# A change to a kernel

A Trainium2 kernel in Tile. Each change is traced through the code before it is run; then its result is given, and at the end why.

## The inputs

From the reference program:

~~~python
D_MODEL = 1024
BATCH = 1
SEQ = 256
DEPTH = 2
CHUNK = 64
N_MEM = 256
EPS = 1e-6
ROPE_BASE = 10000.0
MAX_POS_OFFSET = 16384
RET_HEADS = 4
RET_DK = 96
RET_DV = 96
RET_QK = RET_HEADS * RET_DK
RET_VW = RET_HEADS * RET_DV
HG_HEADS = 4
HG_DK = 128
HG_DV = 96
HG_QK = HG_HEADS * HG_DK
HG_VW = HG_HEADS * HG_DV
LRU_WIDTH = 256
LRU_BLOCKS = 4
LRU_BW = LRU_WIDTH // LRU_BLOCKS
CONV_W = 4
LRU_C = 8.0
D_IN = 2 * RET_QK + 2 * RET_VW + 2 * HG_QK + 2 * HG_VW + 2 * LRU_WIDTH
D_MIX = RET_VW + HG_VW + LRU_WIDTH
X_HEADS = 4
X_HD = D_MODEL // X_HEADS
D_FF = 2816
kernel_name = "hymba_ret_hgrn2_rglru_macaron_encoder"
F32 = jnp.float32
~~~

The reference program's inputs, by name, type and shape:

~~~text
x: float32 [1, 256, 1024]
mem: float32 [1, 256, 1024]
positions: int32 [1, 256]
ffn1_norm_g: float32 [2, 1024]
ffn1_w1: float32 [2, 1024, 2816]
ffn1_w3: float32 [2, 1024, 2816]
ffn1_w2: float32 [2, 2816, 1024]
mix_norm_g: float32 [2, 1024]
w_in: float32 [2, 1024, 3840]
ret_gn_g: float32 [2, 384]
hg_lb_param: float32 [2, 512]
hg_norm_g: float32 [2, 384]
lru_conv_w: float32 [2, 4, 256]
lru_conv_b: float32 [2, 256]
lru_wa: float32 [2, 4, 64, 64]
lru_ba: float32 [2, 256]
lru_wx: float32 [2, 4, 64, 64]
lru_bx: float32 [2, 256]
lru_lambda: float32 [2, 256]
w_out: float32 [2, 1024, 1024]
xattn_norm_g: float32 [2, 1024]
xattn_mem_g: float32 [2, 1024]
xattn_wq: float32 [2, 1024, 1024]
xattn_wkv: float32 [2, 1024, 2048]
xattn_wo: float32 [2, 1024, 1024]
ffn2_norm_g: float32 [2, 1024]
ffn2_w1: float32 [2, 1024, 2816]
ffn2_w3: float32 [2, 1024, 2816]
ffn2_w2: float32 [2, 2816, 1024]
final_norm_g: float32 [1024]
~~~

## The kernel

This version passes the check below. Parts that the changes do not touch are left out, as marked.

~~~python
from contextlib import ExitStack
import concourse.bass as bass
import concourse.tile as tile
from concourse import mybir
from concourse._compat import with_exitstack
F32 = mybir.dt.float32
F32R = mybir.dt.float32r
I32 = mybir.dt.int32
AF = mybir.ActivationFunctionType
ALU = mybir.AluOpType
AX = mybir.AxisListType
P = 128
D = 1024
S = 256
KD = D // P
FF = 2816
KF = FF // P
DEPTH = 2
EPS = 1e-6
NH = 4
CW = 256
SPLIT_AHEAD = 3
LOAD_AHEAD = 5
RAW_BUFS = 4
PART_BUFS = 3
E_BUFS = 1
QE_BUFS = 1
C_ID = 0
C_DEC = C_ID + 128
C_SMK = C_DEC + 4 * 256
C_BMK = C_SMK + 192
C_INV = C_BMK + 128
C_COLS = C_INV + 48
PI_LOW = 3.1415925
TWO_PI_PARTS = (6.28125, 0.00193023681640625, 5.066394805908203e-06, 3.968374073792802e-09)
TWO_PI = 6.283185307179586
GELU_C = 0.7978845608028654
SILU = "silu_and_others"
LNEXP = "natural_log_exp_and_others"
NO_SYNC = mybir.DependencyInfo(mybir.DependencyClass.NoSync, mybir.DependencyReason.DATA)
class Weights:
    def __init__(self, tc, pool, specs):
        self.tc, nc = tc, tc.nc
        self.nc, self.pool, self.specs = nc, pool, specs
        self.raw, self.parts = {}, {}
        self.n_load = self.n_split = self.n_take = 0
    def _load(self):
        i = self.n_load
        self.n_load += 1
        ap, k0, nk, c0, _ = self.specs[i]
        t = self.pool.tile([P, 4, CW], F32, name="w_raw", tag="w_raw", bufs=RAW_BUFS)
        self.nc.sync.dma_start(
            out=t[:, 0:nk, :],
            in_=ap[k0 * P:(k0 + nk) * P, c0:c0 + CW].rearrange("(k p) c -> p k c", p=P),
        )
        self.raw[i] = t
    def _split(self):
        nc, i = self.nc, self.n_split
        self.n_split += 1
        nk = self.specs[i][2]
        t = self.raw.pop(i)
        hi = self.pool.tile([P, 4, CW], F32R, name="w_hi", tag="w_hi", bufs=PART_BUFS)
        lo = self.pool.tile([P, 4, CW], F32R, name="w_lo", tag="w_lo", bufs=PART_BUFS)
        nc.scalar.copy(hi[:, 0:nk, :], t[:, 0:nk, :])
        nc.vector.tensor_tensor(
            out=lo[:, 0:nk, :], in0=t[:, 0:nk, :], in1=hi[:, 0:nk, :].bitcast(F32), op=ALU.subtract
        )
        self.parts[i] = (hi, lo)
    def take(self, key):
        i = self.n_take
        self.n_take += 1
        assert self.specs[i][4] == key, (self.specs[i], key)
        with self.tc.high_priority():
            while self.n_load < min(i + LOAD_AHEAD, len(self.specs)):
                self._load()
            while self.n_split < min(i + SPLIT_AHEAD, len(self.specs)):
                self._split()
        return self.parts.pop(i)
IN_COLS = [1536, 1792, 2048, 2304, 2560, 2816, 0, 256, 512, 3328, 3584, 768, 1024, 1280, 3072]
def weight_specs(a):
    out = []
    def gemm(key, w, nk, cs):
        for c in cs:
            for k0 in range(0, nk, 4):
                out.append((w, k0, min(4, nk - k0), c, key))
    for l in range(DEPTH):
        for f in ("ffn1", "ffn2"):
            if f == "ffn2":
                gemm("in", a["w_in"][l], KD, IN_COLS)
                gemm("kv", a["xattn_wkv"][l], KD, range(0, 2 * D, CW))
                gemm("out", a["w_out"][l], KD, range(0, D, CW))
                gemm("q", a["xattn_wq"][l], KD, range(0, D, CW))
                gemm("o", a["xattn_wo"][l], KD, range(0, D, CW))
            for c in range(0, FF, CW):
                gemm("w1", a[f + "_w1"][l], KD, [c])
                gemm("w3", a[f + "_w3"][l], KD, [c])
            gemm("w2", a[f + "_w2"][l], KF, range(0, D, CW))
    return out
@with_exitstack
def trunk(ctx: ExitStack, tc: tile.TileContext, a: dict, out: bass.AP, stop=None, dbg=None):
    nc = tc.nc
    PSUM = bass.MemoryType.PSUM
    const = ctx.enter_context(tc.tile_pool(name="const", bufs=1))
    keep = ctx.enter_context(tc.tile_pool(name="keep", bufs=1))
    wp = ctx.enter_context(tc.tile_pool(name="wp", bufs=1))
    small = ctx.enter_context(tc.tile_pool(name="small", bufs=2))
    ps = ctx.enter_context(tc.tile_pool(name="ps", bufs=4, space=PSUM))
    class Bank:
        def __init__(self, tag, split=None):
            t = ps.tile([P, 512], F32, name=tag, tag=tag, bufs=4)
            self.ap = t if split is None else t.rearrange("p (u s) -> p u s", u=split)
            self.first = None
        def __getitem__(self, i):
            return self.ap[i]
        def mm(self, acc, lhsT, rhs, begin, stop):
            if begin and self.first is not None:
                with tc.issue_after(self.first.ins):
                    nc.tensor.matmul(acc, lhsT, rhs, start=False, stop=stop, skip_group_check=True)
                return
            i = nc.tensor.matmul(acc, lhsT, rhs, start=begin, stop=stop, skip_group_check=True)
            if begin:
                self.first = i
        def mm3(self, acc, lhs, rhs, begin, stop):
            (lh, ll), (rh, rl) = lhs, rhs
            self.mm(acc, lh, rh, begin, False)
            self.mm(acc, lh, rl, False, False)
            self.mm(acc, ll, rh, False, stop)
    class Act:
        def __init__(self):
            self.table = self.load = None
            self.since = []
        def __call__(self, table, **kw):
            if table != self.table:
                self.load, self.table = nc.scalar.preload_act_table_set(table), table
                for i in self.since:
                    tc.add_manual_dep(self.load.ins, i.ins.name, NO_SYNC, reason="table")
                self.since = []
            with tc.issue_after(self.load.ins):
                self.since.append(nc.scalar.activation(**kw))
    act = Act()
    def mm_bank(split=None):
        return Bank("mm", split)
    def aux_bank():
        return ps.tile([P, 512], F32, name="aux", tag="aux", bufs=4)
    start = ctx.enter_context(ExitStack())
    sp = start.enter_context(tc.tile_pool(name="start", bufs=1))
    x_tok = sp.tile([P, 2, D], F32, name="x_tok")
    cst = const.tile([P, C_COLS], F32, name="cst")
    g_rows = sp.tile([KD, P], F32, name="g_rows")
    with tc.high_priority():
        for t in range(2):
            nc.sync.dma_start(out=x_tok[:, t, :], in_=a["x"][0, t * P:(t + 1) * P, :])
        nc.scalar.dma_start(out=cst[:, 0:P], in_=a["c_cst"][:, 0:P])
        nc.scalar.dma_start(out=g_rows, in_=a["ffn1_norm_g"][0].rearrange("(k p) -> k p", p=P))
    ident = cst[:, C_ID:C_ID + P]
    decay = cst[:, C_DEC:C_DEC + 4 * 256].rearrange("p (h c) -> p h c", h=4)
    smask = cst[:, C_SMK:C_SMK + 192].rearrange("p (l t) -> p l t", l=6)
    bmask = cst[:, C_BMK:C_BMK + 128].rearrange("p (b t) -> p b t", b=4)
    invf = cst[:, C_INV:C_INV + 48]
    ones = const.tile([P, P], F32, name="ones")
    nc.vector.memset(ones, 1.0)
    mean_col = const.tile([P, 1], F32, name="mean_col")
    nc.vector.memset(mean_col, 1.0 / D)
    mhalf = const.tile([P, 8], F32, name="mhalf")
    nc.vector.memset(mhalf, -0.5)
    rows = [("ffn1_norm_g", 8), ("mix_norm_g", 8), ("xattn_norm_g", 8), ("xattn_mem_g", 8), ("ffn2_norm_g", 8),
            ("ret_gn_g", 3), ("hg_norm_g", 3), ("hg_lb_param", 4), ("lru_conv_w", 8),
            ("lru_conv_b", 2), ("lru_ba", 2), ("lru_bx", 2), ("lru_lambda", 2)]
    vec_off, n = {}, 0
    for name, k in rows:
        vec_off[name] = (n, k)
        n += k
    NV = n
    vec = [const.tile([P, NV], F32, name=f"vec{l}") for l in range(DEPTH)]
    vec_rows = [small.tile([NV, P], F32, name=f"vec_rows{l}", bufs=1) for l in range(DEPTH)]
    for l in range(DEPTH):
        for name, k in rows:
            src = a[name][l]
            if name == "lru_conv_w":
                src = src.rearrange("w (k p) -> (w k) p", p=P)
            else:
                src = src.rearrange("(k p) -> k p", p=P)
            o = vec_off[name][0]
            nc.gpsimd.dma_start(out=vec_rows[l][o:o + k, :], in_=src)
    def turn_vectors():
        for l in range(DEPTH):
            tp = aux_bank()
            nc.tensor.transpose(tp[:, 0:NV], vec_rows[l][:, :], ident[0:NV, 0:NV])
            nc.vector.tensor_copy(vec[l], tp[:, 0:NV])
    def col(l, name, i=None):
        o, k = vec_off[name]
        return vec[l][:, o:o + k] if i is None else vec[l][:, o + i:o + i + 1]
    xT = keep.tile([P, KD, S], F32, name="xT")
    W = Weights(tc, wp, weight_specs(a))
    def rsqrt_col(dst, src, n, scale=None):
        if scale is None:
            nc.vector.tensor_scalar(out=dst, in0=src, scalar1=EPS, scalar2=None, op0=ALU.add)
        else:
            nc.vector.tensor_scalar(out=dst, in0=src, scalar1=scale, scalar2=EPS, op0=ALU.mult, op1=ALU.add)
        nc.gpsimd.tensor_tensor(out=dst, in0=dst, in1=mhalf[:, 0:n], op=ALU.pow)
    def split(hi, lo, src, scale=None):
        if scale is None:
            nc.scalar.copy(hi, src)
            nc.vector.tensor_tensor(out=lo, in0=src, in1=hi.bitcast(F32), op=ALU.subtract)
        else:
            nc.scalar.activation(out=hi, in_=src, func=AF.Copy, scale=scale)
            nc.vector.scalar_tensor_tensor(
                out=lo, in0=src, scalar=scale, in1=hi.bitcast(F32), op0=ALU.mult, op1=ALU.subtract)
    def gemm_w(key, nk, x, accs):
        xh, xl = x
        for k0 in range(0, nk, 4):
            wh, wl = W.take(key)
            for m, (bank, acc) in enumerate(accs):
                for k in range(min(4, nk - k0)):
                    sl = slice(m * P, (m + 1) * P)
                    bank.mm3(acc, (wh[:, k, sl], wl[:, k, sl]), (xh[:, k0 + k, :], xl[:, k0 + k, :]),
                             k0 + k == 0, k0 + k == nk - 1)
            yield
    def gemm_x(key, nk, x, bank, begin=True):
        xh, xl = x
        for k0 in range(0, nk, 4):
            wh, wl = W.take(key)
            for t in range(2):
                for k in range(min(4, nk - k0)):
                    sl = slice(t * P, (t + 1) * P)
                    bank.mm3(bank[:, t, :], (xh[:, k0 + k, sl], xl[:, k0 + k, sl]), (wh[:, k, :], wl[:, k, :]),
                             begin and k0 + k == 0, k0 + k == nk - 1)
            yield
    def run(g):
        for _ in g:
            pass
    class Norm:
        def __init__(self, l, name, gains=None):
            self.gains = col(l, name) if gains is None else gains
            self.hi = keep.tile([P, KD, S], F32R, name="xn_hi", tag="xn_hi", bufs=1)
            self.lo = keep.tile([P, KD, S], F32R, name="xn_lo", tag="xn_lo", bufs=1)
            self.ssq = small.tile([P, S], F32, name="ssq", tag="ssq", bufs=2)
        def parts(self, j, xj):
            split(self.hi[:, j, :], self.lo[:, j, :], xj, self.gains[:, j:j + 1])
        def square(self, j, xj):
            if j == 0:
                nc.scalar.square(self.ssq, xj)
            else:
                sq = small.tile([P, S], F32, name="sq", tag="sq", bufs=2)
                nc.scalar.square(sq, xj)
                nc.vector.tensor_tensor(out=self.ssq, in0=self.ssq, in1=sq, op=ALU.add)
        def finish(self):
            pc = aux_bank()
            for t in range(2):
                nc.tensor.matmul(pc[:, t:t + 1], self.ssq[:, t * P:(t + 1) * P], mean_col, start=True, stop=True)
            self.rc = small.tile([P, 2], F32, name="r_col", tag="r_col", bufs=2)
            rsqrt_col(self.rc, pc[:, 0:2], 2)
            dg = small.tile([P, 2, P], F32, name="r_diag", tag="r_diag", bufs=1)
            for t in range(2):
                nc.vector.tensor_scalar(out=dg[:, t, :], in0=ident, scalar1=self.rc[:, t:t + 1], scalar2=None,
                                        op0=ALU.mult)
            pr = aux_bank()
            nc.tensor.matmul(pr[:, 0:S], ones, dg.rearrange("p t c -> p (t c)"), start=True, stop=True)
            self.R = small.tile([P, S], F32, name="R", tag="R", bufs=2)
            nc.scalar.copy(self.R, pr[:, 0:S])
        @property
        def x(self):
            return self.hi, self.lo
    def residual(key, nk, x, scale, nxt):
        for c in range(0, KD, 2):
            banks = [mm_bank(2) for _ in range(2)]
            yield from gemm_w(key, nk, x, [(b, b[:, 0, :]) for b in banks])
            for m in range(2):
                j = c + m
                nc.vector.scalar_tensor_tensor(out=xT[:, j, :], in0=banks[m][:, 0, :], scalar=scale, in1=xT[:, j, :],
                                               op0=ALU.mult, op1=ALU.add)
                nxt.parts(j, xT[:, j, :])
                nxt.square(j, xT[:, j, :])
        nxt.finish()
    def ffn(l, f, nrm, nxt, last=False, setup=None):
        with tc.tile_pool(name="ffn", bufs=2) as fp:
            gh = fp.tile([P, KF, S], F32R, name="g_hi", bufs=1)
            gl = fp.tile([P, KF, S], F32R, name="g_lo", bufs=1)
            if setup is not None:
                setup = setup(fp)
            for c in range(0, KF, 2):
                uv = [mm_bank(2) for _ in range(2)]
                for u, key in enumerate(("w1", "w3")):
                    run(gemm_w(key, KD, nrm.x, [(b, b[:, u, :]) for b in uv]))
                for m in range(2):
                    t = fp.tile([P, 2, S], F32, name="f_t", bufs=2)
                    nc.vector.tensor_tensor(out=t, in0=uv[m].ap, in1=nrm.R[:, None, :].to_broadcast([P, 2, S]),
                                            op=ALU.mult)
                    s = fp.tile([P, S], F32, name="f_s", bufs=2)
                    act(SILU, out=s, in_=t[:, 0, :], func=AF.Silu)
                    nc.vector.tensor_tensor(out=s, in0=s, in1=t[:, 1, :], op=ALU.mult)
                    split(gh[:, c + m, :], gl[:, c + m, :], s)
                if setup is not None:
                    next(setup, None)
            if not last:
                run(residual("w2", KF, (gh, gl), 0.5, nxt))
            else:
                final((gh, gl), fp)
    def final(g, fp):
        fg = fp.tile([P, D], F32, name="fg", bufs=1)
        nc.gpsimd.dma_start(out=fg, in_=a["final_norm_g"][None, :].to_broadcast([P, D]))
        y = fp.tile([P, 2, D], F32, name="y", bufs=1)
        ss = fp.tile([P, 2, 4], F32, name="fss", bufs=1)
        i2 = fp.tile([P, P], F32, name="i2", bufs=1)
        nc.vector.tensor_scalar(out=i2, in0=ident, scalar1=2.0, scalar2=None, op0=ALU.mult)
        for c in range(4):
            bank = mm_bank(2)
# ... lines 308 to 312 left out
            for t in range(2):
                sq = small.tile([P, S], F32, name="sq", tag="sq", bufs=2)
# ... lines 315 to 317 left out
        rc = fp.tile([P, 2], F32, name="frc", bufs=1)
        nc.vector.tensor_reduce(out=rc, in_=ss, axis=AX.X, op=ALU.add)
        rsqrt_col(rc, rc, 2, scale=1.0 / D)
        for c in range(2):
            cs = slice(c * 512, (c + 1) * 512)
            nc.vector.tensor_scalar(out=y[:, 0, cs], in0=y[:, 0, cs], scalar1=rc[:, 0:1], scalar2=None, op0=ALU.mult)
            nc.sync.dma_start(out=out[0, 0:P, cs], in_=y[:, 0, cs])
            nc.scalar.activation(out=y[:, 1, cs], in_=y[:, 1, cs], func=AF.Copy, scale=rc[:, 1:2])
            nc.scalar.dma_start(out=out[0, P:S, cs], in_=y[:, 1, cs])
    def setup_angles(sp):
        pos_i = sp.tile([P, 2], I32, name="pos_i", bufs=1)
        nc.gpsimd.dma_start(out=pos_i, in_=a["positions"][0].rearrange("(t p) -> p t", p=P))
        nc.gpsimd.dma_start(out=cst[:, P:C_COLS], in_=a["c_cst"][:, P:C_COLS])
        pos = sp.tile([P, 2], F32, name="pos", bufs=1)
        nc.vector.tensor_copy(pos, pos_i)
        ang = sp.tile([P, 2, 48], F32, name="ang", bufs=1)
        for t in range(2):
            nc.vector.tensor_scalar(out=ang[:, t, :], in0=invf, scalar1=pos[:, t:t + 1], scalar2=None, op0=ALU.mult)
        kf = sp.tile([P, 2, 48], F32, name="kf", bufs=1)
        magic = 12582912.0
        nc.vector.tensor_scalar(out=kf, in0=ang, scalar1=1.0 / TWO_PI, scalar2=None, op0=ALU.mult)
        nc.vector.tensor_scalar(out=kf, in0=kf, scalar1=magic, scalar2=None, op0=ALU.add)
        nc.vector.tensor_scalar(out=kf, in0=kf, scalar1=magic, scalar2=None, op0=ALU.subtract)
        for part in TWO_PI_PARTS:
            nc.vector.scalar_tensor_tensor(out=ang, in0=kf, scalar=-part, in1=ang, op0=ALU.mult, op1=ALU.add)
        nc.vector.tensor_scalar(out=ang, in0=ang, scalar1=PI_LOW, scalar2=-PI_LOW, op0=ALU.min, op1=ALU.max)
        act(SILU, out=sin, in_=ang, func=AF.Sin)
        act(SILU, out=kf, in_=ang, func=AF.Sin, scale=0.5)
        nc.vector.tensor_tensor(out=kf, in0=kf, in1=kf, op=ALU.mult)
        nc.vector.tensor_scalar(out=cos, in0=kf, scalar1=-2.0, scalar2=1.0, op0=ALU.mult, op1=ALU.add)
    def setup_gates():
        def sm(shape, name):
            return small.tile(shape, F32, name=name, bufs=1)
# ... lines 351 to 361 left out
        for l in range(DEPTH):
            nc.vector.tensor_copy(lam[:, l, :], col(l, "lru_lambda"))
            nc.vector.tensor_scalar(out=ngb[:, l, :], in0=vec[l][:, vec_off["lru_ba"][0]:vec_off["lru_ba"][0] + 4],
                                    scalar1=-1.0, scalar2=None, op0=ALU.mult)
        nc.scalar.activation(out=q, in_=lam, func=AF.Abs)
        act(LNEXP, out=q, in_=q, func=AF.Exp, scale=-1.0)
        nc.vector.tensor_scalar(out=z, in0=q, scalar1=2.0, scalar2=None, op0=ALU.add)
        nc.vector.reciprocal(z, z)
# ... lines 370 to 380 left out
    def setup_mem(l, sp):
        m = sp.tile([P, 2, D], F32, name="m_tok", bufs=1)
        ms = sp.tile([P, 2], F32, name="m_ss", bufs=1)
        for t in range(2):
            nc.gpsimd.dma_start(out=m[:, t, :], in_=a["mem"][0, t * P:(t + 1) * P, :])
        yield
        yield
        for t in range(2):
            sq = sp.tile([P, D], F32, name="m_sq", bufs=1)
            nc.scalar.activation(out=sq, in_=m[:, t, :], func=AF.Square, accum_out=ms[:, t:t + 1])
        rsqrt_col(ms, ms, 2, scale=1.0 / D)
        for t in range(2):
            nc.vector.tensor_scalar(out=m[:, t, :], in0=m[:, t, :], scalar1=ms[:, t:t + 1], scalar2=None, op0=ALU.mult)
        yield
        for j in range(KD):
            tp = aux_bank()
            for t in range(2):
                nc.tensor.transpose(tp[:, t * P:(t + 1) * P], m[:, t, j * P:(j + 1) * P], ident)
            split(mem_h[:, j, :], mem_l[:, j, :], tp[:, 0:S], col(l, "xattn_mem_g", j))
            if j % 2:
                yield
    cos = const.tile([P, 2, 48], F32, name="cos")
    sin = const.tile([P, 2, 48], F32, name="sin")
    lb1 = const.tile([P, 4], F32, name="lb1")
    oml1 = const.tile([P, 4], F32, name="oml1")
    la = const.tile([P, 2, 2], F32, name="la")
    na = const.tile([P, 2, 2], F32, name="na")
    ngb = const.tile([P, 2, 4], F32, name="ngb")
    chunk0 = const.tile([P, S], F32, name="chunk0")
    nc.gpsimd.memset(chunk0, 1.0)
    nc.gpsimd.memset(chunk0[:, 0:S:64], 0.0)
    mem_h = keep.tile([P, KD, S], F32R, name="mem_h")
    mem_l = keep.tile([P, KD, S], F32R, name="mem_l")
    half64 = []
    for i in range(4):
        z = const.tile([P, 192], F32, name=f"half64_{i}")
        nc.gpsimd.memset(z, 0.0)
        half64.append(z)
    def mixer(l, nrm, nxt, kvp):
        with tc.tile_pool(name="mix", bufs=8) as mp:
            R, rc = nrm.R, nrm.rc
            mh = mp.tile([P, KD, S], F32R, name="mix_hi", bufs=1)
            ml = mp.tile([P, KD, S], F32R, name="mix_lo", bufs=1)
            def tokens_out(tok, j, gain):
                for i in range(3):
                    tp = aux_bank()
                    for t in range(2):
                        nc.tensor.transpose(tp[:, t * P:(t + 1) * P], tok[:, t, i * P:(i + 1) * P], ident)
                    split(mh[:, j + i, :], ml[:, j + i, :], tp[:, 0:S], col(l, gain, i))
            def w_pair(dst, j):
                bank = mm_bank(2)
                yield from gemm_w("in", KD, nrm.x, [(bank, bank[:, 0, :]), (bank, bank[:, 1, :])])
                with tc.high_priority():
                    nc.vector.tensor_tensor(out=dst[:, j:j + 2, :], in0=bank.ap,
                                            in1=R[:, None, :].to_broadcast([P, 2, S]), op=ALU.mult)
            def log_sigmoid(v, **kw):
                act(LNEXP, out=v, in_=kw.get("src", v), func=AF.Exp, scale=-1.0, bias=kw.get("bias", 0.0))
                act(LNEXP, out=v, in_=v, func=AF.Ln, bias=1.0)
            hf = mp.tile([P, 4, S], F32, name="hf", tag="t4")
            hk = mp.tile([P, 4, S], F32, name="hk", tag="t4")
            hq = mp.tile([P, 4, S], F32, name="hq", tag="t4")
# ... lines 442 to 459 left out
            rqk = [mp.tile([P, 768], F32, name="rqk", tag="t4") for _ in range(2)]
            rv = mp.tile([P, 2, 384], F32, name="rv", bufs=1)
            rg = mp.tile([P, 2, 384], F32, name="rg", bufs=1)
            hi = mp.tile([P, 2, 384], F32, name="hi", bufs=1)
            hg = mp.tile([P, 2, 384], F32, name="hg", bufs=1)
# ... lines 465 to 467 left out
            def x_cols(c):
                acc = mm_bank(2)
                run(gemm_x("in", KD, nrm.x, acc))
                with tc.high_priority():
                    for dst, d0, s0, n in dest[c]:
                        for t in range(2):
                            o = dst[t][:, d0:d0 + n] if dst is rqk else dst[:, t, d0:d0 + n]
                            nc.scalar.activation(out=o, in_=acc[:, t, s0:s0 + n], func=AF.Copy, scale=rc[:, t:t + 1])
            O_h = mp.tile([P, 2, 384], F32, name="oh", tag="t4")
            hg_E, hg_q = {}, {}
            def hgrn_decay(h):
                G = mp.tile([P, S], F32, name="G", tag="t1", bufs=2)
                nc.vector.tensor_tensor_scan(out=G, data0=chunk0, data1=hf[:, h, :], initial=0.0,
                                             op0=ALU.mult, op1=ALU.subtract if neg else ALU.add)
                E = mp.tile([P, 8, S], F32, name="E", tag="E", bufs=E_BUFS)
# ... lines 483 to 511 left out
                qe = mp.tile([P, 6, S], F32, name="qe", tag="qe", bufs=QE_BUFS)
# ... lines 513 to 516 left out
            def hgrn(h, t):
# ... lines 518 to 533 left out
                m = mp.tile([P, 6, 32], F32, name="hm", tag="hm", bufs=2)
                nc.vector.tensor_tensor(out=m, in0=sb, in1=smask, op=ALU.mult)
                r = mp.tile([P, 32], F32, name="hr", tag="hr", bufs=2)
                nc.vector.tensor_reduce(out=r, in_=m.rearrange("p l t -> p t l"), axis=AX.X, op=ALU.add)
                s = mp.tile([P, P], F32, name="hs", tag="hs", bufs=3)
# ... lines 539 to 543 left out
                if t:
                    po.mm(po[:, 0, :], E[:, 7, 0:P], E[:, 7, P:S], True, True)
                    sx = mp.tile([P, P], F32, name="hs", tag="hs", bufs=3)
# ... lines 547 to 551 left out
            def head_norm(o, gate, center):
                for t in range(2):
                    o4 = o[:, t, :].rearrange("p (h e) -> p h e", h=4)
                    st = small.tile([P, 4], F32, name="st", tag="st", bufs=4)
# ... lines 556 to 560 left out
                    sq = mp.tile([P, 2, S], F32, name="sq", tag="t2", bufs=3)
                    sq = sq.rearrange("p a b -> p (a b)")[:, 0:384]
                    nc.scalar.square(sq, o[:, t, :])
                    st = small.tile([P, 4], F32, name="st", tag="st", bufs=4)
# ... lines 565 to 569 left out
            lru = [mp.tile([P, 4, S], F32, name="lru", tag="t4") for _ in range(3)]
# ... lines 571 to 589 left out
            def tanh_and_silu():
                for j in range(2):
                    act(SILU, out=gt[:, j, :], in_=gr[:, j, :], func=AF.Tanh, scale=na[:, l, j:j + 1])
                u = mp.tile([P, 2, S], F32, name="gelu", tag="t2", bufs=3)
                nc.scalar.square(u, lg)
                nc.vector.tensor_scalar(out=u, in0=u, scalar1=GELU_C * 0.044715, scalar2=GELU_C, op0=ALU.mult, op1=ALU.add)
                nc.vector.tensor_tensor(out=u, in0=u, in1=lg, op=ALU.mult)
                act(SILU, out=u, in_=u, func=AF.Tanh)
                nc.vector.scalar_tensor_tensor(out=lg, in0=u, scalar=1.0, in1=lg, op0=ALU.add, op1=ALU.mult)
                for g in (hg, rg):
                    act(SILU, out=g, in_=g, func=AF.Silu)
# ... lines 601 to 613 left out
            qT = mp.tile([96, 4, S], F32, name="qT", tag="t4")
            kT = mp.tile([96, 4, S], F32, name="kT", tag="t4")
            def rope():
                for t in range(2):
# ... lines 618 to 621 left out
                    ro = mp.tile([P, 768], F32, name="ro", tag="t4")
                    r8 = ro.rearrange("p (h e) -> p h e", h=8)
                    tm = [mp.tile([P, 8, 48], F32, name="tm", tag="t2", bufs=3) for _ in range(2)]
# ... lines 625 to 636 left out
            def hgrn_head(h):
                hgrn(h, 0)
                hgrn(h, 1)
            O_r = mp.tile([P, 2, 384], F32, name="or", tag="t4")
            def ret(h):
# ... lines 642 to 644 left out
                s = mp.tile([P, 384], F32, name="rs", tag="rs", bufs=2)
# ... lines 646 to 655 left out
            k_mem = kvp.tile([P, KD, S], F32, name="k_mem")
            v_mem = kvp.tile([P, 2, D], F32, name="v_mem")
            def keys(c):
                bank = mm_bank(2)
                run(gemm_w("kv", KD, (mem_h, mem_l), [(bank, bank[:, 0, :]), (bank, bank[:, 1, :])]))
                with tc.high_priority():
                    nc.scalar.copy(k_mem[:, c:c + 2, :], bank.ap)
            def values(c):
                bank = mm_bank(2)
                run(gemm_x("kv", KD, (mem_h, mem_l), bank))
                with tc.high_priority():
                    nc.scalar.copy(v_mem[:, :, c * CW:(c + 1) * CW], bank.ap)
# ... lines 668 to 703 left out
    def attention(l, nrm, nxt, k_mem, v_mem):
        with tc.tile_pool(name="att", bufs=1) as ap:
            oh = ap.tile([P, KD, S], F32R, name="o_hi")
            ol = ap.tile([P, KD, S], F32R, name="o_lo")
            r16 = small.tile([P, 2], F32, name="r16", tag="r16", bufs=2)
            nc.vector.tensor_scalar(out=r16, in0=nrm.rc, scalar1=1.0 / 16, scalar2=None, op0=ALU.mult)
            for h in range(NH):
                bank = mm_bank(2)
                run(gemm_w("q", KD, nrm.x, [(bank, bank[:, 0, :]), (bank, bank[:, 1, :])]))
                qh = ap.tile([P, 2, S], F32R, name="q_hi", bufs=2)
                ql = ap.tile([P, 2, S], F32R, name="q_lo", bufs=2)
                split(qh, ql, bank.ap)
                kh = ap.tile([P, 2, S], F32R, name="k_hi", bufs=2)
                kl = ap.tile([P, 2, S], F32R, name="k_lo", bufs=2)
                split(kh, kl, k_mem[:, 2 * h:2 * h + 2, :])
                vh = ap.tile([P, 2, S], F32R, name="v_hi", bufs=2)
                vl = ap.tile([P, 2, S], F32R, name="v_lo", bufs=2)
# ... lines 721 to 727 left out
                nb = small.tile([P, 2], F32, name="nb", tag="nb", bufs=2)
                nc.vector.tensor_reduce(out=nb, in_=sc.ap, axis=AX.X, op=ALU.max, negate=True)
                nc.vector.tensor_tensor(out=nb, in0=nb, in1=r16, op=ALU.mult)
                p = ap.tile([P, 2, S], F32, name="p", bufs=2)
                sm = small.tile([P, 2], F32, name="sm", tag="sm", bufs=2)
# ... lines 733 to 743 left out
                ph = ap.tile([P, 2, S], F32R, name="p_hi", bufs=2)
                pl = ap.tile([P, 2, S], F32R, name="p_lo", bufs=2)
                split(ph, pl, tp)
                po = Bank("aux", 2)
                for e in range(2):
                    es = slice(e * P, (e + 1) * P)
                    for m in range(2):
                        po.mm3(po[:, e, :], (vh[:, m, es], vl[:, m, es]), (ph[:, m, :], pl[:, m, :]), m == 0, m == 1)
                split(oh[:, 2 * h:2 * h + 2, :], ol[:, 2 * h:2 * h + 2, :], po.ap)
            run(residual("o", KD, (oh, ol), 1.0, nxt))
    tp = aux_bank()
    nc.tensor.transpose(tp[:, 0:KD], g_rows, ident[0:KD, 0:KD])
    g0 = const.tile([P, KD], F32, name="g0")
    nc.vector.tensor_copy(g0, tp[:, 0:KD])
    nrm = Norm(0, "ffn1_norm_g", g0)
    xb = [Bank("aux", 2) for _ in range(4)]
    for t in range(2):
        for j in range(KD):
            nc.tensor.transpose(xb[j // 2][:, j % 2, t * P:(t + 1) * P], x_tok[:, t, j * P:(j + 1) * P], ident)
    for j in range(KD):
        nrm.parts(j, xb[j // 2][:, j % 2, :])
    for j in range(0, KD, 2):
        nc.vector.tensor_copy(xT[:, j:j + 2, :], xb[j // 2].ap)
        nrm.square(j, xT[:, j, :])
        nrm.square(j + 1, xT[:, j + 1, :])
    nrm.finish()
    def dump():
        nc.sync.dma_start(out=out[0].rearrange("(p j) s -> p j s", p=P), in_=xT.rearrange("p (a b) s -> p a (b s)", b=4))
    start.close()
    gates_w = []
    def setup(l):
        def steps(sp):
            gw = keep.tile([P, 2, 2, P], F32, name="gw", tag="gw", bufs=1)
            gates_w.append(gw)
            yield
            yield
            if l == 0:
                setup_angles(sp)
            yield
            nc.gpsimd.memset(gw, 0.0)
            for i, w in enumerate(("lru_wa", "lru_wx")):
                for q in range(2):
                    qs = slice(64 * q, 64 * q + 64)
                    nc.gpsimd.dma_start(out=gw[qs, i, :, qs], in_=a[w][l].rearrange("(b q) c d -> q c b d", q=2)[q])
            if l == 0:
                yield
                turn_vectors()
            yield from setup_mem(l, sp)
        return steps
    for l in range(DEPTH):
        nxt = Norm(l, "mix_norm_g")
        if stop != "mix":
            ffn(l, "ffn1", nrm, nxt, setup=setup(l))
            nrm = nxt
        if stop == "ffn":
            return dump()
        with tc.tile_pool(name="kvp", bufs=1) as kvp:
            nxt = Norm(l, "xattn_norm_g")
            k = mixer(l, nrm, nxt, kvp)
            if stop == "mix":
                return dump()
            nrm = nxt
            nxt = Norm(l, "ffn2_norm_g")
            attention(l, nrm, nxt, *k)
            if stop == "att":
                return dump()
            nrm = nxt
        last = l == DEPTH - 1
        nxt = None if last else Norm(l + 1, "ffn1_norm_g")
        ffn(l, "ffn2", nrm, nxt, last)
        nrm = nxt
_INS = ["x", "mem", "positions", "ffn1_norm_g", "ffn1_w1", "ffn1_w3", "ffn1_w2", "mix_norm_g", "w_in",
        "ret_gn_g", "hg_lb_param", "hg_norm_g", "lru_conv_w", "lru_conv_b", "lru_wa", "lru_ba", "lru_wx",
        "lru_bx", "lru_lambda", "w_out", "xattn_norm_g", "xattn_mem_g", "xattn_wq", "xattn_wkv", "xattn_wo",
        "ffn2_norm_g", "ffn2_w1", "ffn2_w3", "ffn2_w2", "final_norm_g"]
_OUTS = [((1, S, D), "float32")]
_INV_FREQ = [
# ... lines 821 to 826 left out
    0.000215443477, 0.00017782794, 0.000146779916, 0.000121152756]
def _constants():
    import numpy as np
    cst = np.zeros((P, C_COLS), np.float32)
    cst[:, C_ID:C_ID + P] = np.eye(P)
    p = np.arange(P)
    dec = np.zeros((P, 4, 256))
    for h in range(4):
        lg = np.log1p(-2.0 ** (-5.0 - h))
        for b, (j0, t0) in enumerate(((0, 0), (0, 128))):
            j, t = (j0 + p)[:, None], (t0 + p)[None, :]
            same = j // 64 == t // 64
            dist = np.where(same, np.abs(t - j), t - j)
            ok = same | (j // 64 < t // 64)
            dec[:, h, b * 128:(b + 1) * 128] = np.where(ok, np.exp(lg * np.where(ok, dist, 0)), 0.0) * 96 ** -0.5
    cst[:, C_DEC:C_DEC + 4 * 256] = dec.reshape(P, -1)
    jj, tt = (p % 32)[:, None], np.arange(32)[None, :]
    smk = np.zeros((P, 6, 32))
    for i, b in enumerate((16, 8, 4, 2, 1)):
        smk[:, i] = (jj // (2 * b) == tt // (2 * b)) & (jj // b != tt // b)
    smk[:, 5] = jj == tt
    cst[:, C_SMK:C_SMK + 192] = smk.reshape(P, -1)
    cst[:, C_BMK:C_BMK + 128] = (p[:, None] // 32 == np.arange(P)[None, :] // 32)
    cst[:, C_INV:C_INV + 48] = np.array(_INV_FREQ, np.float32)[None, :]
    return cst
def kernel(**inputs):
    import numpy as _np
    import concourse.bacc as _bacc
    import concourse.tile as _tile
    from concourse import mybir as _mybir
    from concourse.bass_utils import run_bass_kernel_spmd as _run
    nc = _bacc.Bacc("TRN2", target_bir_lowering=False, num_devices=1)
    src = {name: _np.ascontiguousarray(inputs[name]) for name in _INS}
    src["c_cst"] = _constants()
    arrays, args = {}, {}
    for name, arr in src.items():
        arrays[f"in_{name}_dram"] = arr
        args[name] = nc.dram_tensor(f"in_{name}_dram", arr.shape, _mybir.dt.from_np(arr.dtype),
                                    kind="ExternalInput").ap()
    shape, dtype = _OUTS[0]
    o = nc.dram_tensor("out_0_dram", shape, _mybir.dt.from_np(_np.dtype(dtype)), kind="ExternalOutput").ap()
    with _tile.TileContext(nc) as tc:
        trunk(tc, args, o)
    r = _run(nc, [arrays], core_ids=[0])
    return r.results[0]["out_0_dram"]
~~~

## The check

Each version is built for the chip and then run in the instruction-level simulator with its race detector on. The run must end, and the outputs must be finite and agree with the reference within bounds. A version can fail by a data race, a semaphore race, a deadlock, NaN or inf, wrong values, a read of memory that it has not written, or a refusal by the build. The simulator fills memory that was never written with NaN and refuses most reads of bytes that still belong to an earlier tile. Tile gives a tile its slot at its first write; tiles of one tag take their slots in the order in which the code first writes them, while other ready work may be reordered; a deadlock over slots is found when the kernel is built.

## Change 1, to the kernel above

~~~diff
--- before.py
+++ after.py
@@ -1,3 +1,4 @@
+from collections import namedtuple
 from contextlib import ExitStack
 import concourse.bass as bass
 import concourse.tile as tile
@@ -39,25 +40,24 @@
 LNEXP = "natural_log_exp_and_others"
 NO_SYNC = mybir.DependencyInfo(mybir.DependencyClass.NoSync, mybir.DependencyReason.DATA)
 class Weights:
-    def __init__(self, tc, pool, specs):
-        self.tc, nc = tc, tc.nc
-        self.nc, self.pool, self.specs = nc, pool, specs
+    def __init__(self, tc, pool, flat, pieces):
+        self.tc, self.nc, self.pool = tc, tc.nc, pool
+        self.flat, self.pieces = flat, pieces
         self.raw, self.parts = {}, {}
-        self.n_load = self.n_split = self.n_take = 0
+        self.n_load = self.n_split = self.n_take = self.off = 0
     def _load(self):
         i = self.n_load
         self.n_load += 1
-        ap, k0, nk, c0, _ = self.specs[i]
-        t = self.pool.tile([P, 4, CW], F32, name="w_raw", tag="w_raw", bufs=RAW_BUFS)
+        n = self.pieces[i].nk * CW
+        t = self.pool.tile([P, 4 * CW], F32, name="w_raw", tag="w_raw", bufs=RAW_BUFS)
         self.nc.sync.dma_start(
-            out=t[:, 0:nk, :],
-            in_=ap[k0 * P:(k0 + nk) * P, c0:c0 + CW].rearrange("(k p) c -> p k c", p=P),
-        )
-        self.raw[i] = t
+            out=t[:, 0:n], in_=self.flat[self.off:self.off + P * n].rearrange("(p c) -> p c", p=P))
+        self.off += P * n
+        self.raw[i] = t.rearrange("p (k c) -> p k c", k=4)
     def _split(self):
         nc, i = self.nc, self.n_split
         self.n_split += 1
-        nk = self.specs[i][2]
+        nk = self.pieces[i].nk
         t = self.raw.pop(i)
         hi = self.pool.tile([P, 4, CW], F32R, name="w_hi", tag="w_hi", bufs=PART_BUFS)
         lo = self.pool.tile([P, 4, CW], F32R, name="w_lo", tag="w_lo", bufs=PART_BUFS)
@@ -69,33 +69,38 @@
     def take(self, key):
         i = self.n_take
         self.n_take += 1
-        assert self.specs[i][4] == key, (self.specs[i], key)
+        assert self.pieces[i].key == key, (self.pieces[i], key)
         with self.tc.high_priority():
-            while self.n_load < min(i + LOAD_AHEAD, len(self.specs)):
+            while self.n_load < min(i + LOAD_AHEAD, len(self.pieces)):
                 self._load()
-            while self.n_split < min(i + SPLIT_AHEAD, len(self.specs)):
+            while self.n_split < min(i + SPLIT_AHEAD, len(self.pieces)):
                 self._split()
         return self.parts.pop(i)
 IN_COLS = [1536, 1792, 2048, 2304, 2560, 2816, 0, 256, 512, 3328, 3584, 768, 1024, 1280, 3072]
-def weight_specs(a):
+Piece = namedtuple("Piece", "key name l k0 nk c0")
+def weight_pieces():
     out = []
-    def gemm(key, w, nk, cs):
+    def gemm(key, name, l, nk, cs):
         for c in cs:
             for k0 in range(0, nk, 4):
-                out.append((w, k0, min(4, nk - k0), c, key))
+                out.append(Piece(key, name, l, k0, min(4, nk - k0), c))
     for l in range(DEPTH):
         for f in ("ffn1", "ffn2"):
             if f == "ffn2":
-                gemm("in", a["w_in"][l], KD, IN_COLS)
-                gemm("kv", a["xattn_wkv"][l], KD, range(0, 2 * D, CW))
-                gemm("out", a["w_out"][l], KD, range(0, D, CW))
-                gemm("q", a["xattn_wq"][l], KD, range(0, D, CW))
-                gemm("o", a["xattn_wo"][l], KD, range(0, D, CW))
+                gemm("in", "w_in", l, KD, IN_COLS)
+                gemm("kv", "xattn_wkv", l, KD, range(0, 2 * D, CW))
+                gemm("out", "w_out", l, KD, range(0, D, CW))
+                gemm("q", "xattn_wq", l, KD, range(0, D, CW))
+                gemm("o", "xattn_wo", l, KD, range(0, D, CW))
             for c in range(0, FF, CW):
-                gemm("w1", a[f + "_w1"][l], KD, [c])
-                gemm("w3", a[f + "_w3"][l], KD, [c])
-            gemm("w2", a[f + "_w2"][l], KF, range(0, D, CW))
+                gemm("w1", f + "_w1", l, KD, [c])
+                gemm("w3", f + "_w3", l, KD, [c])
+            gemm("w2", f + "_w2", l, KF, range(0, D, CW))
     return out
+VECTORS = [("ffn1_norm_g", 8), ("mix_norm_g", 8), ("xattn_norm_g", 8), ("xattn_mem_g", 8), ("ffn2_norm_g", 8),
+           ("ret_gn_g", 3), ("hg_norm_g", 3), ("hg_lb_param", 4), ("lru_conv_w", 8),
+           ("lru_conv_b", 2), ("lru_ba", 2), ("lru_bx", 2), ("lru_lambda", 2)]
+NV = sum(k for _, k in VECTORS)
 @with_exitstack
 def trunk(ctx: ExitStack, tc: tile.TileContext, a: dict, out: bass.AP, stop=None, dbg=None):
     nc = tc.nc
@@ -142,16 +147,14 @@
         return Bank("mm", split)
     def aux_bank():
         return ps.tile([P, 512], F32, name="aux", tag="aux", bufs=4)
-    start = ctx.enter_context(ExitStack())
-    sp = start.enter_context(tc.tile_pool(name="start", bufs=1))
-    x_tok = sp.tile([P, 2, D], F32, name="x_tok")
+    xT = keep.tile([P, KD, S], F32, name="xT")
     cst = const.tile([P, C_COLS], F32, name="cst")
-    g_rows = sp.tile([KD, P], F32, name="g_rows")
+    vec = const.tile([P, DEPTH, NV], F32, name="vec")
     with tc.high_priority():
-        for t in range(2):
-            nc.sync.dma_start(out=x_tok[:, t, :], in_=a["x"][0, t * P:(t + 1) * P, :])
+        for j in (0, 4):
+            nc.sync.dma_start(out=xT[:, j:j + 4, :], in_=a["x_t"][:, j:j + 4, :])
+        nc.scalar.dma_start(out=vec, in_=a["vectors"])
         nc.scalar.dma_start(out=cst[:, 0:P], in_=a["c_cst"][:, 0:P])
-        nc.scalar.dma_start(out=g_rows, in_=a["ffn1_norm_g"][0].rearrange("(k p) -> k p", p=P))
     ident = cst[:, C_ID:C_ID + P]
     decay = cst[:, C_DEC:C_DEC + 4 * 256].rearrange("p (h c) -> p h c", h=4)
     smask = cst[:, C_SMK:C_SMK + 192].rearrange("p (l t) -> p l t", l=6)
@@ -163,35 +166,14 @@
     nc.vector.memset(mean_col, 1.0 / D)
     mhalf = const.tile([P, 8], F32, name="mhalf")
     nc.vector.memset(mhalf, -0.5)
-    rows = [("ffn1_norm_g", 8), ("mix_norm_g", 8), ("xattn_norm_g", 8), ("xattn_mem_g", 8), ("ffn2_norm_g", 8),
-            ("ret_gn_g", 3), ("hg_norm_g", 3), ("hg_lb_param", 4), ("lru_conv_w", 8),
-            ("lru_conv_b", 2), ("lru_ba", 2), ("lru_bx", 2), ("lru_lambda", 2)]
     vec_off, n = {}, 0
-    for name, k in rows:
+    for name, k in VECTORS:
         vec_off[name] = (n, k)
         n += k
-    NV = n
-    vec = [const.tile([P, NV], F32, name=f"vec{l}") for l in range(DEPTH)]
-    vec_rows = [small.tile([NV, P], F32, name=f"vec_rows{l}", bufs=1) for l in range(DEPTH)]
-    for l in range(DEPTH):
-        for name, k in rows:
-            src = a[name][l]
-            if name == "lru_conv_w":
-                src = src.rearrange("w (k p) -> (w k) p", p=P)
-            else:
-                src = src.rearrange("(k p) -> k p", p=P)
-            o = vec_off[name][0]
-            nc.gpsimd.dma_start(out=vec_rows[l][o:o + k, :], in_=src)
-    def turn_vectors():
-        for l in range(DEPTH):
-            tp = aux_bank()
-            nc.tensor.transpose(tp[:, 0:NV], vec_rows[l][:, :], ident[0:NV, 0:NV])
-            nc.vector.tensor_copy(vec[l], tp[:, 0:NV])
     def col(l, name, i=None):
         o, k = vec_off[name]
-        return vec[l][:, o:o + k] if i is None else vec[l][:, o + i:o + i + 1]
-    xT = keep.tile([P, KD, S], F32, name="xT")
-    W = Weights(tc, wp, weight_specs(a))
+        return vec[:, l, o:o + k] if i is None else vec[:, l, o + i:o + i + 1]
+    W = Weights(tc, wp, a["weights"], weight_pieces())
     def rsqrt_col(dst, src, n, scale=None):
         if scale is None:
             nc.vector.tensor_scalar(out=dst, in0=src, scalar1=EPS, scalar2=None, op0=ALU.add)
@@ -230,10 +212,11 @@
         for _ in g:
             pass
     class Norm:
-        def __init__(self, l, name, gains=None):
-            self.gains = col(l, name) if gains is None else gains
-            self.hi = keep.tile([P, KD, S], F32R, name="xn_hi", tag="xn_hi", bufs=1)
-            self.lo = keep.tile([P, KD, S], F32R, name="xn_lo", tag="xn_lo", bufs=1)
+        def __init__(self, l, name, mem=False):
+            self.gains = col(l, name)
+            if not mem:
+                self.hi = keep.tile([P, KD, S], F32R, name="xn_hi", tag="xn_hi", bufs=1)
+                self.lo = keep.tile([P, KD, S], F32R, name="xn_lo", tag="xn_lo", bufs=1)
             self.ssq = small.tile([P, S], F32, name="ssq", tag="ssq", bufs=2)
         def parts(self, j, xj):
             split(self.hi[:, j, :], self.lo[:, j, :], xj, self.gains[:, j:j + 1])
@@ -244,7 +227,7 @@
                 sq = small.tile([P, S], F32, name="sq", tag="sq", bufs=2)
                 nc.scalar.square(sq, xj)
                 nc.vector.tensor_tensor(out=self.ssq, in0=self.ssq, in1=sq, op=ALU.add)
-        def finish(self):
+        def finish(self, R=None):
             pc = aux_bank()
             for t in range(2):
                 nc.tensor.matmul(pc[:, t:t + 1], self.ssq[:, t * P:(t + 1) * P], mean_col, start=True, stop=True)
@@ -256,7 +239,7 @@
                                         op0=ALU.mult)
             pr = aux_bank()
             nc.tensor.matmul(pr[:, 0:S], ones, dg.rearrange("p t c -> p (t c)"), start=True, stop=True)
-            self.R = small.tile([P, S], F32, name="R", tag="R", bufs=2)
+            self.R = small.tile([P, S], F32, name="R", tag="R", bufs=2) if R is None else R
             nc.scalar.copy(self.R, pr[:, 0:S])
         @property
         def x(self):
@@ -326,7 +309,7 @@
             nc.scalar.dma_start(out=out[0, P:S, cs], in_=y[:, 1, cs])
     def setup_angles(sp):
         pos_i = sp.tile([P, 2], I32, name="pos_i", bufs=1)
-        nc.gpsimd.dma_start(out=pos_i, in_=a["positions"][0].rearrange("(t p) -> p t", p=P))
+        nc.gpsimd.dma_start(out=pos_i, in_=a["pos"])
         nc.gpsimd.dma_start(out=cst[:, P:C_COLS], in_=a["c_cst"][:, P:C_COLS])
         pos = sp.tile([P, 2], F32, name="pos", bufs=1)
         nc.vector.tensor_copy(pos, pos_i)
@@ -361,7 +344,7 @@
         lam, q, z, h = (sm([P, 2, 2], "sp_" + n) for n in "lqzh")
         for l in range(DEPTH):
             nc.vector.tensor_copy(lam[:, l, :], col(l, "lru_lambda"))
-            nc.vector.tensor_scalar(out=ngb[:, l, :], in0=vec[l][:, vec_off["lru_ba"][0]:vec_off["lru_ba"][0] + 4],
+            nc.vector.tensor_scalar(out=ngb[:, l, :], in0=vec[:, l, vec_off["lru_ba"][0]:vec_off["lru_ba"][0] + 4],
                                     scalar1=-1.0, scalar2=None, op0=ALU.mult)
         nc.scalar.activation(out=q, in_=lam, func=AF.Abs)
         act(LNEXP, out=q, in_=q, func=AF.Exp, scale=-1.0)
@@ -379,24 +362,20 @@
         nc.vector.tensor_scalar(out=la, in0=lam, scalar1=-8.0, scalar2=None, op0=ALU.mult)
         nc.vector.tensor_scalar(out=na, in0=lam, scalar1=8.0, scalar2=None, op0=ALU.mult)
     def setup_mem(l, sp):
-        m = sp.tile([P, 2, D], F32, name="m_tok", bufs=1)
-        ms = sp.tile([P, 2], F32, name="m_ss", bufs=1)
-        for t in range(2):
-            nc.gpsimd.dma_start(out=m[:, t, :], in_=a["mem"][0, t * P:(t + 1) * P, :])
+        m = sp.tile([P, KD, S], F32, name="m_t", bufs=1)
+        nc.gpsimd.dma_start(out=m, in_=a["mem_t"])
         yield
-        yield
-        for t in range(2):
-            sq = sp.tile([P, D], F32, name="m_sq", bufs=1)
-            nc.scalar.activation(out=sq, in_=m[:, t, :], func=AF.Square, accum_out=ms[:, t:t + 1])
-        rsqrt_col(ms, ms, 2, scale=1.0 / D)
-        for t in range(2):
-            nc.vector.tensor_scalar(out=m[:, t, :], in0=m[:, t, :], scalar1=ms[:, t:t + 1], scalar2=None, op0=ALU.mult)
-        yield
+        if l == 0:
+            n = Norm(l, "xattn_mem_g", mem=True)
+            for j in range(KD):
+                n.square(j, m[:, j, :])
+                if j % 4 == 3:
+                    yield
+            n.finish(R_mem)
+            yield
         for j in range(KD):
-            tp = aux_bank()
-            for t in range(2):
-                nc.tensor.transpose(tp[:, t * P:(t + 1) * P], m[:, t, j * P:(j + 1) * P], ident)
-            split(mem_h[:, j, :], mem_l[:, j, :], tp[:, 0:S], col(l, "xattn_mem_g", j))
+            nc.vector.tensor_tensor(out=m[:, j, :], in0=m[:, j, :], in1=R_mem, op=ALU.mult)
+            split(mem_h[:, j, :], mem_l[:, j, :], m[:, j, :], col(l, "xattn_mem_g", j))
             if j % 2:
                 yield
     cos = const.tile([P, 2, 48], F32, name="cos")
@@ -409,6 +388,7 @@
     chunk0 = const.tile([P, S], F32, name="chunk0")
     nc.gpsimd.memset(chunk0, 1.0)
     nc.gpsimd.memset(chunk0[:, 0:S:64], 0.0)
+    R_mem = const.tile([P, S], F32, name="R_mem")
     mem_h = keep.tile([P, KD, S], F32R, name="mem_h")
     mem_l = keep.tile([P, KD, S], F32R, name="mem_l")
     half64 = []
@@ -751,25 +731,14 @@
                         po.mm3(po[:, e, :], (vh[:, m, es], vl[:, m, es]), (ph[:, m, :], pl[:, m, :]), m == 0, m == 1)
                 split(oh[:, 2 * h:2 * h + 2, :], ol[:, 2 * h:2 * h + 2, :], po.ap)
             run(residual("o", KD, (oh, ol), 1.0, nxt))
-    tp = aux_bank()
-    nc.tensor.transpose(tp[:, 0:KD], g_rows, ident[0:KD, 0:KD])
-    g0 = const.tile([P, KD], F32, name="g0")
-    nc.vector.tensor_copy(g0, tp[:, 0:KD])
-    nrm = Norm(0, "ffn1_norm_g", g0)
-    xb = [Bank("aux", 2) for _ in range(4)]
-    for t in range(2):
-        for j in range(KD):
-            nc.tensor.transpose(xb[j // 2][:, j % 2, t * P:(t + 1) * P], x_tok[:, t, j * P:(j + 1) * P], ident)
+    nrm = Norm(0, "ffn1_norm_g")
     for j in range(KD):
-        nrm.parts(j, xb[j // 2][:, j % 2, :])
-    for j in range(0, KD, 2):
-        nc.vector.tensor_copy(xT[:, j:j + 2, :], xb[j // 2].ap)
+        nrm.parts(j, xT[:, j, :])
+    for j in range(KD):
         nrm.square(j, xT[:, j, :])
-        nrm.square(j + 1, xT[:, j + 1, :])
     nrm.finish()
     def dump():
         nc.sync.dma_start(out=out[0].rearrange("(p j) s -> p j s", p=P), in_=xT.rearrange("p (a b) s -> p a (b s)", b=4))
-    start.close()
     gates_w = []
     def setup(l):
         def steps(sp):
@@ -780,14 +749,8 @@
             if l == 0:
                 setup_angles(sp)
             yield
-            nc.gpsimd.memset(gw, 0.0)
-            for i, w in enumerate(("lru_wa", "lru_wx")):
-                for q in range(2):
-                    qs = slice(64 * q, 64 * q + 64)
-                    nc.gpsimd.dma_start(out=gw[qs, i, :, qs], in_=a[w][l].rearrange("(b q) c d -> q c b d", q=2)[q])
-            if l == 0:
-                yield
-                turn_vectors()
+            nc.gpsimd.dma_start(out=gw, in_=a["gates_w"][l])
+            yield
             yield from setup_mem(l, sp)
         return steps
     for l in range(DEPTH):
@@ -812,10 +775,6 @@
         nxt = None if last else Norm(l + 1, "ffn1_norm_g")
         ffn(l, "ffn2", nrm, nxt, last)
         nrm = nxt
-_INS = ["x", "mem", "positions", "ffn1_norm_g", "ffn1_w1", "ffn1_w3", "ffn1_w2", "mix_norm_g", "w_in",
-        "ret_gn_g", "hg_lb_param", "hg_norm_g", "lru_conv_w", "lru_conv_b", "lru_wa", "lru_ba", "lru_wx",
-        "lru_bx", "lru_lambda", "w_out", "xattn_norm_g", "xattn_mem_g", "xattn_wq", "xattn_wkv", "xattn_wo",
-        "ffn2_norm_g", "ffn2_w1", "ffn2_w3", "ffn2_w2", "final_norm_g"]
 _OUTS = [((1, S, D), "float32")]
 _INV_FREQ = [
     1.0, 0.825404167, 0.681292057, 0.562341332, 0.464158893, 0.383118689, 0.316227764, 0.261015743, 0.215443477,
@@ -849,6 +808,29 @@
     cst[:, C_BMK:C_BMK + 128] = (p[:, None] // 32 == np.arange(P)[None, :] // 32)
     cst[:, C_INV:C_INV + 48] = np.array(_INV_FREQ, np.float32)[None, :]
     return cst
+def _pack(inputs):
+    import numpy as np
+    v = {name: np.asarray(arr) for name, arr in inputs.items()}
+    def feature_major(arr):
+        return np.ascontiguousarray(arr[0].T.reshape(KD, P, S).transpose(1, 0, 2))
+    out = {"x_t": feature_major(v["x"]), "mem_t": feature_major(v["mem"])}
+    out["pos"] = np.ascontiguousarray(v["positions"].reshape(2, P).T)
+    out["final_norm_g"] = np.ascontiguousarray(v["final_norm_g"])
+    rows = [v[name].reshape(DEPTH, k, P) for name, k in VECTORS]
+    out["vectors"] = np.ascontiguousarray(np.concatenate(rows, axis=1).transpose(2, 0, 1))
+    gates = np.zeros((DEPTH, 2, 64, 2, 2, 2, 64), np.float32)
+    for i, name in enumerate(("lru_wa", "lru_wx")):
+        w = v[name].reshape(DEPTH, 2, 2, 64, 64)
+        for q in range(2):
+            gates[:, q, :, i, :, q, :] = w[:, :, q].transpose(0, 2, 1, 3)
+    out["gates_w"] = gates.reshape(DEPTH, P, 2, 2, P)
+    flat = []
+    for p in weight_pieces():
+        w = v[p.name][p.l, p.k0 * P:(p.k0 + p.nk) * P, p.c0:p.c0 + CW]
+        flat.append(w.reshape(p.nk, P, CW).transpose(1, 0, 2).reshape(-1))
+    out["weights"] = np.concatenate(flat)
+    out["c_cst"] = _constants()
+    return out
 def kernel(**inputs):
     import numpy as _np
     import concourse.bacc as _bacc
@@ -856,8 +838,7 @@
     from concourse import mybir as _mybir
     from concourse.bass_utils import run_bass_kernel_spmd as _run
     nc = _bacc.Bacc("TRN2", target_bir_lowering=False, num_devices=1)
-    src = {name: _np.ascontiguousarray(inputs[name]) for name in _INS}
-    src["c_cst"] = _constants()
+    src = _pack(inputs)
     arrays, args = {}, {}
     for name, arr in src.items():
         arrays[f"in_{name}_dram"] = arr
~~~

### Trace

1. Hunks in the diff's order.
- Import: adds `namedtuple`.
- `Weights`: takes a flat DRAM vector plus pieces. Tag `w_raw` becomes `[P, 4*CW]`, and `self.off` is a running offset.
- `take`, `weight_pieces`, `VECTORS`, `NV`: metadata only.
- Start: the `start` pool, `x_tok` and `g_rows` go. `xT` and one `vec` `[P, 2, NV]` are loaded by DMA.
- `vec_rows` and `turn_vectors` go, and `col` indexes `vec[:, l, ...]`.
- `Norm` gains `mem=`, and `finish` gains `R=`.
- `setup_angles` reads `a["pos"]`.
- `setup_gates` reads `vec[:, l, ...]`.
- `setup_mem`: `m` becomes `[P, KD, S]`. It has a new yield pattern, `R_mem`, and no transposes.
- `R_mem`: a const tile `[P, S]`.
- First norm: reads `xT` directly.
- `steps`: one DMA for `gw`, then an unconditional yield.
- Host: `_INS` goes, `_pack` is added.

2. Weight stream. For a piece with nk = 4, n = 1024. The host appends `w.reshape(nk, P, CW).transpose(1, 0, 2)`, so partition p holds nk*256 contiguous values. The device reads `flat[off:off + 128*1024]` as `(p c)`. First piece: off 0. Second: 131072. A `w2` tail piece has k0 = 20 and min(4, 2) = 2, so n = 512 and off grows by 65536. Both sides walk `weight_pieces()`. `_split` reads `t[:, 0:nk, :]` of the `(k c)` view, which is columns 0 to nk*256-1, exactly the written ones. Layout and order agree.

3. Do the slots of `w_raw` change? The size stays 4096 bytes per partition, with 4 slots. Loads run to i+5 and splits to i+3. The first take loads 0..4 with 4 slots; load 4 needs slot 0, which is freed by split 0. Splits 0..2 follow in the same call and depend only on loads 0..2. No cycle.

4. Vectors. NV = 40+3+3+4+8+8 = 66. The host reshapes each parameter to `(DEPTH, k, P)`, concatenates on axis 1 and transposes to `(P, DEPTH, 66)`. `lru_conv_w` `[l, w, 256]` reshapes to row w*2+k, the same as the old `(w k) p`. `lru_ba` then `lru_bx` sit adjacent, so the four-wide slice in `setup_gates` holds. The `vec` DMA is issued before any `col` reader, and Tile tracks that dependency.

5. Start. `x_t[p, j, s] = x[0, s, j*128+p]`, which is what the transposes gave. Two DMAs cover j 0..3 and 4..7. `nrm.parts` reads `xT[:, j, :]` in SBUF. In `split`, the vector engine's inputs both start at partition 0, so they share a quadrant. `ident` is still loaded, as `cst[:, 0:P]`, for `finish`.

6. Gates. Host `gates[:, q, d, i, b, q, e]` flattens to partition q*64+d and column q*64+e. The old DMA wrote `gw[qs, i, :, qs]` from `q c b d`. With block = 2b+q, `w[:, :, q].transpose(0, 2, 1, 3)` gives (l, c, b, d), which matches. Zeros fill the rest.

7. Does the memory norm compute the right thing? `mem_t` is feature-major. The squares over j accumulate into `ssq`. `finish(R_mem)` makes the row-broadcast reciprocal root via `mean_col` = 1/D. Then `m * R_mem`, split with gains, equals the old normalised and transposed value. `R_mem` is written when l = 0 and read at both layers, and the memory input is the same.

8. Could the small tags lock? `ssq` has 2 buffers. The first norm's tile is finished before `ffn`. The memory norm's `ssq` is first written inside ffn1, and the mix norm's `ssq` in `residual` afterwards. `r_col` has 2 and `r_diag` 1, each read promptly. `nrm.R` stays live in one `R` slot, and the memory norm takes none, since R is passed. `xn_hi` is not requested with `mem=True`. Closed.

9. Does space grow? `m_t` is 8 KiB, as `m_tok` was. `m_sq`, `vec_rows`, `g_rows` and `x_tok` leave. `R_mem` adds 1 KiB. No growth that matters.

10. How often is the setup generator driven? In `ffn`: `for c in range(0, KF, 2)` with KF = 2816 // 128 = 22 gives 11 trips (c = 0, 2, ..., 20), each doing `next(setup, None)`. After the loop comes only `run(residual(...))`, and nothing drains the generator. Exactly 11 advances exist, so code after the 11th yield is never traced.

11. Count for the old version at l = 0: yields 1, 2; angles; 3; gates; 4; `turn_vectors` and the memory DMA; 5; 6; squares and scale; 7; j = 0,1; 8; j = 2,3; 9; j = 4,5; 10; j = 6,7; 11. All eight j are done by the 11th advance, with no slack.

12. Count for the new version at l = 0.
- Advance 1: the `gw` tile.
- Advance 2: nothing.
- Advance 3: `setup_angles`.
- Advance 4: the `gw` DMA.
- Advance 5: the `mem_t` DMA.
- Advance 6: squares j = 0..3, stopping at `if j % 4 == 3: yield`.
- Advance 7: squares j = 4..7.
- Advance 8: `n.finish(R_mem)`.
- Advance 9: splits of j = 0,1.
- Advance 10: j = 2,3.
- Advance 11: j = 4,5.

A 12th advance would be needed for j = 6,7, and it never comes. The `if l == 0:` yield before `turn_vectors` became unconditional, the two bare yields in `setup_mem` fell to one, and three were added inside `if l == 0`.

13. Does anything else write `mem_h[:, 6:8, :]` and `mem_l[:, 6:8, :]` before use? Both are `keep` tiles with tags of their own, written only by `split(mem_h[:, j, :], mem_l[:, j, :], ...)`. In layer 0 the last written index is 5. Layer 1 has yields 1..4, the DMA at 5, then j pairs at 6..9, so all eight get written, but that comes after layer 0's mixer.

14. Who reads them? `keys(c)` runs `gemm_w("kv", KD, (mem_h, mem_l), ...)` and `values(c)` runs `gemm_x`. For k0 = 4, k = 2,3 they pass `xh[:, 6, :]` and `xh[:, 7, :]`, through `mm3`. The calls themselves are in omitted lines, but the weight order has "kv" pieces between "in" and "out" at layer 0, and `take` asserts the key, so layer 0 must consume them.

15. What do the bytes hold? The `keep` slot of `mem_h` is shared with no earlier tile, so those bytes are never-written memory, filled with NaN. The matmul reads NaN and adds it into PSUM. `nc.scalar.copy(k_mem..., bank.ap)` carries it to `k_mem`, and likewise to `v_mem`. Attention then makes everything NaN. This is no ordering matter: the writing instructions do not exist, so every schedule meets it.

16. Remaining: `pos` is `[2, P].T`, so partition p column t = position t*128+p, as before. The bodies in partly omitted functions, `setup_gates` among them, cannot be seen in full.

17. Weighing. Layout, slots, space and engine legality close. One certain fault remains: the layer 0 setup needs 12 advances and gets 11, so feature blocks 6 and 7 of the memory operands are unwritten when the kv matmuls read them. The bytes are fresh and not another tile's, so the expected showing is NaN met in the kv product. A report phrased as an unwritten read is the nearby alternative.

Verdict before the run: it produces NaN or inf (chance of passing: 3 in 100).

### Result

The version read memory that it had not written, or went out of bounds.

~~~text
RuntimeError: Attempt to read data for sbuf tensor mem_h_94 (id: 21) accessed memory that's uninitialized
~~~

## Trying a fix

Steps 12 to 14 found this: `mem_h_94` is the `mem_h` tile, whose blocks 6 and 7 await a twelfth advance at layer 0. A repair must remove one yield; the formerly conditional one after the `gw` load separates only two independent loads.

~~~diff
--- before.py
+++ after.py
@@ -751,5 +751,4 @@
             yield
             nc.gpsimd.dma_start(out=gw, in_=a["gates_w"][l])
-            yield
             yield from setup_mem(l, sp)
         return steps
~~~

Layer 0 now loads `gw` and `m` in advance 4, squares in 5 and 6, finishes in 7 and splits pairs in 8 to 11, so all eight blocks exist. Layer 1 ends at 8. No tile or byte is added, and `m_t` has its own slot. The remaining risk is a value error or a fault in a left-out line that the unwritten read hid; the printed layouts agree, so passing is likely. Chance of passing: 91 in 100.

The patched version passed the check.

The run confirms that layer 0 now writes all eight blocks before the kv products, so the patch cures the fault; the patched version was not run on a chip. It gives up the advance between the `gw` and `mem_t` loads. The try's "must remove one yield" is too strong: draining the generator after the loop in `ffn` would also write the two blocks before the mixer (not run). Layer 0 still has no spare advance.

## Why change 1 failed

The deciding rule, that bytes must be written before a read, is in the message and the stated check; the count is in the code. Before the change, the old generator's 11 yields matched the loop's 11 advances exactly, and only that fit protected these lines. The result on a chip would be unreliable too (not run): without those writes the products use whatever SBUF holds.

The trace in hindsight. The cause was right, but the predicted symptom was not. Steps 10 to 14 decided it, by their counts and by the "kv" products as readers.

Step 12 explains its correct count wrongly: "the two bare yields in `setup_mem` fell to one". Three unconditional yields outside the loop fell to one, since the one after the scaling also went. With the `if l == 0:` yield kept at layer 0 and three added, 11 becomes 12; the step's own terms would give 13. The patched version brings the count back to 11.

Step 15, "The matmul reads NaN and adds it into PSUM", and step 17, "the expected showing is NaN met in the kv product", are false: the read itself was refused as uninitialized.

Step 14 rested on left-out calls of `keys` and `values`, inferred from the order of the weight pieces. The result supports that a read of `mem_h` occurs.

Step 8's "each read promptly" is too broad: `x_cols` scales by the mix norm's `rc`, an `r_col` tile, only after its "in" products. The pass of the patched version shows that no slot locks over it.

To carry over. When a change alters the `yield`s of a generator that a fixed-length loop advances, or the length of that loop, count yields against advances per layer, and check that the loop reaches the last write, or that something drains the rest, before its tiles are read. Here the bytes left unwritten showed as an uninitialized read, before any NaN result.
